# A change to a kernel

A Trainium2 kernel in Tile. Each change is traced through the code before it is run; then its result is given, and at the end why.

## The inputs

From the reference program:

~~~python
D_MODEL = 1024
BATCH = 1
SEQ = 1024
DEPTH = 1
DEC_BATCH = 8
DEC_SEQ = 16
PAST_LEN = 1024
CHUNK = 64
Q_BLOCK = 128
D_MIX = D_MODEL
HEAD_DIM = 64
SB_HEADS = D_MIX // (4 * HEAD_DIM)
SB_WIDTH = SB_HEADS * HEAD_DIM
FOX_HEADS = D_MIX // (4 * HEAD_DIM)
FOX_WIDTH = FOX_HEADS * HEAD_DIM
SSD_INNER = D_MIX - SB_WIDTH - FOX_WIDTH
SSD_HEAD_DIM = 64
SSD_HEADS = SSD_INNER // SSD_HEAD_DIM
SSD_GROUPS = 2
SSD_HEADS_PER_GROUP = SSD_HEADS // SSD_GROUPS
SSD_STATE = 128
SSD_CONV = 4
SSD_CHUNK = CHUNK
CONV_DIM = SSD_INNER + 2 * SSD_GROUPS * SSD_STATE
IN_SIZES = (SB_WIDTH, SB_WIDTH, SB_WIDTH, FOX_WIDTH, FOX_WIDTH, FOX_WIDTH, FOX_HEADS, SSD_INNER, CONV_DIM, SSD_HEADS)
N_IN = 3 * SB_WIDTH + 3 * FOX_WIDTH + FOX_HEADS + SSD_INNER + CONV_DIM + SSD_HEADS
MEM_LEN = 256
X_HEADS = 4
X_HEAD_DIM = D_MODEL // X_HEADS
D_FF = ((8 * D_MODEL + 3 * 256 - 1) // (3 * 256)) * 256
EPS = 1e-6
kernel_name = 'hybrid_sb_ssd_fox_stream_step'
~~~

The reference program's inputs, by name, type and shape:

~~~text
x_prompt: float32 [1, 1024, 1024]
x_sample: float32 [8, 16, 1024]
cache_sb_k: float32 [1, 8, 1024, 4, 64]
cache_sb_v: float32 [1, 8, 1024, 4, 64]
cache_fox_k: float32 [1, 8, 1024, 4, 64]
cache_fox_v: float32 [1, 8, 1024, 4, 64]
cache_fox_logf: float32 [1, 8, 1024, 4]
state_ssm: float32 [1, 8, 8, 64, 128]
state_conv: float32 [1, 8, 3, 1024]
cache_mem_k: float32 [1, 8, 256, 4, 256]
cache_mem_v: float32 [1, 8, 256, 4, 256]
mem_prompt: float32 [1, 256, 1024]
norm_mix_g: float32 [1, 1024]
w_in: float32 [1, 1024, 3084]
fox_b_f: float32 [1, 4]
conv_w: float32 [1, 4, 1024]
conv_b: float32 [1, 1024]
dt_bias: float32 [1, 8]
a_log: float32 [1, 8]
d_skip: float32 [1, 8]
ssd_norm_g: float32 [1, 512]
w_out: float32 [1, 1024, 1024]
norm_x_g: float32 [1, 1024]
mem_norm_g: float32 [1, 1024]
wq_x: float32 [1, 1024, 1024]
wk_x: float32 [1, 1024, 1024]
wv_x: float32 [1, 1024, 1024]
wo_x: float32 [1, 1024, 1024]
norm_ffn_g: float32 [1, 1024]
w_gate: float32 [1, 1024, 2816]
w_up: float32 [1, 1024, 2816]
w_down: float32 [1, 2816, 1024]
final_norm_g: float32 [1024]
~~~

## The kernel

This version passes the check below. Parts that the changes do not touch are left out, as marked.

~~~python
from contextlib import ExitStack, nullcontext
import concourse.bass as bass
import concourse.tile as tile
from concourse import mybir
from concourse.masks import make_identity
from concourse._compat import with_exitstack
F32 = mybir.dt.float32
F32R = mybir.dt.float32r
I32 = mybir.dt.int32
AF = mybir.ActivationFunctionType
ALU = mybir.AluOpType
AX = mybir.AxisListType.X
PSUM = bass.MemoryType.PSUM
DRAM = bass.MemoryType.DRAM
P = 128
D = 1024
KT = D // P
SEQ = 1024
DEC_B = 8
DEC_S = 16
PAST = 1024
T = SEQ + DEC_B * DEC_S
NBLK = T // P
CW = 384
GW = (256, 320)
GB = (0, 4, 9)
HT = T // 2
NCH = T // CW
DFF = 2816
NFT = DFF // P
EPS = 1e-6
NEG = -float(2.0 ** 100)
QS = 0.125
# ... lines 34 to 40 left out
GROUP = 4000
PIECE = 256
NL, NR = 3, 19
# ... lines 44 to 51 left out
C_SQ, C_SK, C_SV, C_FQ, C_FK, C_FV, C_Z, C_XBC, C_DT = 0, 256, 512, 768, 1024, 1280, 1540, 2052, 3076
def f32(x):
    return x.bitcast(F32)
@with_exitstack
def tile_hybrid_step(ctx: ExitStack, tc: tile.TileContext, a: dict):
    nc = tc.nc
    ACT, DVE, POOL, PE, SP = nc.scalar, nc.vector, nc.gpsimd, nc.tensor, nc.sync
    cst = ctx.enter_context(tc.tile_pool(name="cst", bufs=1))
    sm = ctx.enter_context(tc.tile_pool(name="sm", bufs=12))
    left, right, over, acts = (ctx.enter_context(ExitStack()) for _ in range(4))
# ... lines 62 to 68 left out
    ring = over.enter_context(tc.tile_pool(name="ring", bufs=3, side="right"))
# ... lines 70 to 72 left out
    pso = ctx.enter_context(tc.tile_pool(name="pso", bufs=PO_, space=PSUM))
# ... lines 74 to 76 left out
    def f_pool(name, bufs, side="left"):
        return tc.tile_pool(name=name, bufs=bufs, side=side, reuse_waits="tile")
# ... lines 79 to 81 left out
        return wsp.tile([P, T], dt, tag="ws", name="ws")
# ... lines 83 to 90 left out
    def pd():
        return ps_t(psd, "d")
    def pS():
        return ps_t(pss, "s")
    def pT():
        return ps_t(pst, "t")
    o_all = ps_t(pso, "o")
# ... lines 98 to 103 left out
    def pool_tt(out, in0, in1, op):
        for a0, a1 in pieces_of(out.shape[1]):
            POOL.tensor_tensor(out=out[:, a0:a1], in0=in0[:, a0:a1], in1=in1[:, a0:a1], op=op)
    def small(n, dt=F32):
        return sm.tile([P, 16], dt, tag="sm", name="sm")[:, :n]
    xm = act_t(F32)
    for i in range(2):
        SP.dma_start(out=xm[:, i * D:(i + 1) * D], in_=a["mem_prompt"][0, i * P:(i + 1) * P, :])
    rows = xc_t()
    for i, g in enumerate(("norm_mix_g", "norm_x_g", "norm_ffn_g", "mem_norm_g", "conv_b")):
        SP.dma_start(out=rows[8 * i:8 * i + 8, :P], in_=a[g][0].rearrange("(k p) -> k p", p=P))
    SP.dma_start(out=rows[40:72, :P], in_=a["conv_w"][0].rearrange("i (k p) -> (i k) p", p=P))
# ... lines 116 to 118 left out
        SP.dma_start(out=first_raw[-1].rearrange("p (k n) -> p k n", n=512),
                     in_=a["wk_x"][0][k0 * P:(k0 + 2) * P, 0:512].rearrange("(k p) n -> p k n", p=P))
# ... lines 121 to 124 left out
    mhalf = cst.tile([P, 1], F32, name="mhalf")
# ... lines 126 to 131 left out
        POOL.affine_select(out=t0[:, :P], in_=t0[:, :P], compare_op=op, fill=NEG, base=0,
                           pattern=[[-1, P]], channel_multiplier=1)
# ... lines 134 to 159 left out
        DVE.tensor_tensor(out=quad, in0=quad, in1=fold.unsqueeze(1).to_broadcast([P, 2, 16]), op=ALU.mult)
# ... lines 161 to 174 left out
        DVE.tensor_tensor(out=base[:, 96:128], in0=base[:, 224:256], in1=base[:, 256:288], op=ALU.max)
# ... lines 176 to 204 left out
    h_sc = dram([T, D], F32, "hsc")
    hid_sc = dram([NFT, P, T], F32, "hidsc")
    def rstd_of(ss, n, inv):
        v, r, t, r2 = small(n), small(n), small(n), small(n)
        POOL.tensor_scalar(v, ss, inv, EPS, ALU.mult, ALU.add)
        POOL.tensor_tensor(out=r, in0=v, in1=mhalf.to_broadcast([P, n]), op=ALU.pow)
        DVE.scalar_tensor_tensor(t, r, -0.5, r, ALU.mult, ALU.mult)
        DVE.tensor_tensor(out=t, in0=t, in1=v, op=ALU.mult)
        DVE.scalar_tensor_tensor(r2, t, 1.5, r, ALU.add, ALU.mult)
        return r2
    def norm_T(xs, g, hl, width, inplace=None):
        n = len(xs)
        xn = xs if inplace is not None else [ws_t() for _ in range(n)]
        ss = small(n)
        for i in range(n):
            ACT.activation(inplace if inplace is not None else xn[i][:, :D], xs[i], AF.Square,
                           accum_out=ss[:, i:i + 1])
# ... lines 222 to 225 left out
        hi, lo = hl()
# ... lines 227 to 234 left out
    def act_pair(width=CW):
        hi, lo = act_t(), act_t()
# ... lines 237 to 240 left out
    def split_into(hi, lo, raw, eng=POOL):
# ... lines 242 to 246 left out
    def split_unit(raw, n):
        hi, lo = unit_pair()
# ... lines 249 to 252 left out
    def w_unit(srcs, k0, nk, raw=None, pair=None, eng=POOL):
# ... lines 254 to 264 left out
        hi, lo = pair or unit_pair()
        for i, r in enumerate(raws):
            sl = slice(i * nk_ * n, (i + 1) * nk_ * n)
# ... lines 268 to 270 left out
    def mm3(out, ah, al, bh, bl, start, stop):
        PE.matmul(out, ah, bh, start=start, stop=False)
        PE.matmul(out, ah, bl, start=False, stop=False)
        PE.matmul(out, al, bh, start=False, stop=stop)
    def together(emits):
        with tc.high_priority(GROUP):
            first = emits[0]()
# ... lines 278 to 314 left out
    def x_rows(blk, c0=0, n=D):
# ... lines 316 to 333 left out
        DVE.tensor_tensor(out=y, in0=y, in1=t, op=ALU.mult)
        DVE.tensor_tensor(out=q, in0=y, in1=y, op=ALU.mult)
# ... lines 336 to 345 left out
        for _ in g:
            pass
    def weave(main, fill, n, key=None):
        for _ in main:
# ... lines 350 to 354 left out
    def norm_in(c):
        xs = []
# ... lines 357 to 360 left out
        def hl():
# ... lines 362 to 364 left out
    def split(hi, lo, src, scale=None):
# ... lines 366 to 371 left out
    def consume_qk(i, nb, scale, pk=None, sk=None):
        def consume(c, ps):
            hl = [sg_t(F32R)[:, :CW] for _ in range(2)]
# ... lines 375 to 395 left out
    def proj_v(m, c0, pv, sv, extra=0):
# ... lines 397 to 412 left out
        for t, i, x0, x1 in ((qs, iq, 0, 1), (kh, ik, 0, 0), (kl, ik, 1, 1)):
# ... lines 414 to 416 left out
        SP.dma_start(out=vt, in_=v_sc[m][0:SEQ, h * 64:(h + 1) * 64].rearrange("(k p) d -> p k d", p=P))
# ... lines 418 to 420 left out
        for c0, w, emit in pieces:
# ... lines 422 to 433 left out
        for c0, w, fk in fkb:
            ACT.activation(sp[:, c0:c0 + w], fk, AF.Identity, bias=fq, scale=-1.0)
        for i, (c0, w, emit) in enumerate(pieces):
# ... lines 437 to 451 left out
            (DVE if e == "D" else POOL).tensor_scalar(s, s, mx[:, 5:6], None, ALU.mult)
        return sp
    def prompt_rows(m, qs, kh, kl, qb, fcb=None, fq=None):
# ... lines 455 to 457 left out
        for c0 in range(0, n, 512):
            w = min(512, n - c0)
            def emit(ps, c0=c0, w=w):
                q = qs[:, qb * P:(qb + 1) * P]
                last = c0 + w == n
# ... lines 463 to 470 left out
    def prompt_av(h, qp, w0, w1, vt, kt_row):
# ... lines 472 to 483 left out
        for k0 in range(0, nk // 2, 2):
            n = min(2, nk // 2 - k0)
            pfs = [weights_T(k0 + i) for i in range(n)]
            def one(i, j, start):
                last = k0 + i == nk // 2 - 1
                q_, sl = (slice(P, 256), slice(256, 384)) if last and j else (slice(0, 256), slice(j * 256, j * 256 + 256))
# ... lines 490 to 495 left out
        hl = sg_t(F32R).rearrange("p (x t) -> p x t", x=2)[0:64]
# ... lines 497 to 505 left out
        SP.dma_start(out=f32(mix_sc[kt_row, :, r0:r0 + 64, qp * 256:(qp + 1) * 256]).rearrange("x d t -> d x t"),
                     in_=f32(hl))
    def sg2_t(dt=F32):
        return ptp.tile([P, 256], dt, tag="so", name="so", bufs=4)
    def prompt_units(m, h, fcb_of=None):
# ... lines 511 to 515 left out
        def row(qb):
            load()
            qs, kh, kl, _ = env["st"]
# ... lines 519 to 550 left out
        SP.dma_start(out=a["p_fox_logf"][0, 0].rearrange("(k p) h -> p k h", p=P), in_=lf[:, 0:8, :])
        SP.dma_start(out=a["s_fox_logf"][0].rearrange("b q h -> (b q) h"), in_=lf[:, 8, :])
        lp, tri = sg_t(), sg_t()
        SP.dma_start(out=lp[:, :256], in_=a["cache_fox_logf"][0].rearrange("b (c k) h -> (b c) (k h)", k=64))
        triu, ones, before = (tri[:, i * P:(i + 1) * P] for i in range(3))
        POOL.memset(tri[:, :384], 1.0)
        POOL.affine_select(out=triu, in_=triu, compare_op=ALU.is_ge, fill=0.0, base=0, pattern=[[1, P]],
                           channel_multiplier=-1)
        b3 = before.rearrange("p (b t) -> p b t", t=16)
        POOL.affine_select(out=b3, in_=b3, compare_op=ALU.is_ge, fill=0.0, base=-1, pattern=[[16, 8], [1, 16]],
                           channel_multiplier=-1)
        POOL.affine_select(out=b3, in_=b3, compare_op=ALU.is_ge, fill=0.0, base=0, pattern=[[-16, 8], [0, 16]],
                           channel_multiplier=1)
# ... lines 564 to 573 left out
        for hf in range(2):
# ... lines 575 to 578 left out
        SP.dma_start(out=fc_sc, in_=fr[0:4, :SEQ])
# ... lines 580 to 585 left out
        for out, src in ((x8, lf[:, 8, :]), (t8, tot)):
# ... lines 587 to 593 left out
        DVE.tensor_tensor(out=lp[:, 256:512].rearrange("p (h k) -> p h k", h=4),
                          in0=lp[:, 256:512].rearrange("p (h k) -> p h k", h=4),
                          in1=tp[:, 0:4].unsqueeze(2).to_broadcast([P, 4, 64]), op=ALU.add)
# ... lines 597 to 599 left out
        DVE.tensor_tensor(out=n8, in0=n8, in1=tp[:32, 32:48], op=ALU.add)
        SP.dma_start(out=fs_sc.rearrange("h b (c k) -> (b c) h k", k=64),
                     in_=lp[:, 256:512].rearrange("p (h k) -> p h k", h=4))
        SP.dma_start(out=fn_sc, in_=n8)
        yield
        y8 = sg2_t()
        DVE.tensor_tensor(out=y8[0:32, :P].rearrange("p (b t) -> p b t", t=DEC_S),
                          in0=n8.unsqueeze(1).to_broadcast([32, 8, DEC_S]),
                          in1=bmask32.unsqueeze(2).to_broadcast([32, 8, DEC_S]), op=ALU.mult)
# ... lines 609 to 614 left out
        SP.dma_start(out=t[:, :SEQ], in_=fc_sc[h:h + 1, :].to_broadcast([P, SEQ]))
# ... lines 616 to 656 left out
        SP.dma_start(out=sct, in_=a["state_conv"][0].rearrange("b i c -> (b i) c"))
# ... lines 658 to 666 left out
        def f(blk, ps):
            t, zt = sg2_t(), sg_t()
            gate(zt[:, :256], ps[:, :256], t, 0.5)
            SP.dma_start(out=z_sc[blk * P:(blk + 1) * P, n * 256:(n + 1) * 256], in_=zt[:, :256])
            if n == 0:
                DVE.tensor_tensor(out=dts[:, blk, :], in0=ps[:, 256:264], in1=hb[:, 4:12], op=ALU.add)
# ... lines 673 to 679 left out
    def mem_proj(xm, aux):
        mh, ml = act_pair(256)
        drain(norm_T([xm[:, i * D:(i + 1) * D] for i in range(2)], g_mem, lambda: (mh, ml), 256, xm[:, 2 * D:]))
# ... lines 683 to 685 left out
        for n, (w, j, k0, sc, out) in enumerate(work):
# ... lines 687 to 692 left out
            for i in range(2):
                for k in range(2):
                    sl = slice(i * P, (i + 1) * P)
# ... lines 696 to 703 left out
    def decode_units(m):
        ck = (a["cache_sb_k"], a["cache_fox_k"])[m][0].rearrange("b k h d -> b k (h d)")
        cv = (a["cache_sb_v"], a["cache_fox_v"])[m][0].rearrange("b k h d -> b k (h d)")
# ... lines 707 to 764 left out
        def av(p, w, hold):
# ... lines 766 to 785 left out
            for hf in range(2):
                raws = []
                for b2 in range(2):
                    raw = ring.tile([P, 1056], F32, tag=("wh", "wl")[b2], name="vr")
# ... lines 790 to 804 left out
            hl = sg2_t(F32R)[:, :128].rearrange("p (n x t) -> p n x t", n=2, x=2)
# ... lines 806 to 810 left out
    def ssd_gen():
# ... lines 812 to 821 left out
        SP.dma_start(out=gB, in_=a["ssd_norm_g"].to_broadcast([P, 512]))
        ACT.activation(gB, gB, AF.Copy, scale=0.5)
        POOL.memset(sc[:, 1024:1544], 1.0)
        POOL.affine_select(out=triu, in_=triu, compare_op=ALU.is_ge, fill=0.0, base=0, pattern=[[1, P]],
                           channel_multiplier=-1)
        bt3 = btri.rearrange("p (b t) -> p b t", t=DEC_S)
        bo3 = bones.rearrange("p (b t) -> p b t", t=DEC_S)
        POOL.affine_select(out=bt3, in_=bt3, compare_op=ALU.is_ge, fill=0.0, base=0,
                           pattern=[[DEC_S, DEC_B], [1, DEC_S]], channel_multiplier=-1)
        POOL.affine_select(out=bt3, in_=bt3, compare_op=ALU.is_ge, fill=0.0, base=0,
                           pattern=[[-DEC_S, DEC_B], [0, DEC_S]], channel_multiplier=1)
# ... lines 833 to 839 left out
        DVE.tensor_tensor(out=av.rearrange(d3, h=8), in0=dts,
                          in1=negA.unsqueeze(1).to_broadcast([P, NBLK, 8]), op=ALU.mult)
# ... lines 842 to 852 left out
        DVE.tensor_tensor(out=te, in0=ps[:, 128:200], in1=acum, op=ALU.subtract)
# ... lines 854 to 858 left out
        at = sg2_t()
        DVE.tensor_copy(at[:72, :P], ps[:72, :P])
        SP.dma_start(out=ac_sc, in_=at[:72, :P])
# ... lines 862 to 885 left out
        def prepare(i, A, B):
            xT, br, zt, Bn, cb, xn, xd, xe, xD = views(A, B)
            hs = slice(8 * i, 8 * i + 8)
# ... lines 889 to 918 left out
                (DVE if CBE[g] == "D" else POOL).tensor_tensor(out=b3, in0=b3, in1=cb[:, g * P:(g + 1) * P].unsqueeze(1).to_broadcast([P, 4, P]),
                                  op=ALU.mult)
        def states(i, A, B, t1):
            xT, br, zt, Bn, cb, xn, xd, xe, xD = views(A, B)
            hs = slice(8 * i, 8 * i + 8)
# ... lines 924 to 935 left out
            else:
                hs_, cps = [], []
                for g, t in enumerate(st8):
# ... lines 939 to 941 left out
                    cv = bass.AP(cp.tensor, cp.offset, [list(cp.ap[0]), [144, 8], [1, 16]])
# ... lines 943 to 946 left out
                for hf in range(2):
# ... lines 948 to 955 left out
                    for b in range(4):
# ... lines 957 to 960 left out
                        h0 = sg_t()
                        ACT.copy(h0, tp)
                        for g in range(2):
                            PE.matmul(yo[:, g * 256:(g + 1) * 256], cps[g][:, bb * P:(bb + 1) * P],
                                      h0[:, g * 256:(g + 1) * 256], start=bb == 0 and g == 0, stop=bb == 7,
                                      skip_group_check=True)
# ... lines 967 to 980 left out
        def outputs(i, A, B, t1):
# ... lines 982 to 988 left out
            ss = small(1)
# ... lines 990 to 992 left out
        def write(i, t1):
# ... lines 994 to 996 left out
            hi, lo = t1.bitcast(F32R), sg_t(F32R)
# ... lines 998 to 1001 left out
        order, last = [8, 0, 1, 2, 3, 4, 5, 6, 7], None
        A, nxt = load(order[0]), None
        B = act_t(F32)
# ... lines 1005 to 1012 left out
        for n, i in enumerate(order):
# ... lines 1014 to 1033 left out
            last = (i, t1)
            if n == 8:
                final.append(lambda: write(i, t1))
            if n < 8:
# ... lines 1038 to 1040 left out
                A, B = A1, B1
# ... lines 1042 to 1052 left out
    first = dense_T(w_in, uc, [(C_SQ, consume_qk(0, 0, QS)), (C_SQ + P, consume_qk(1, 1, QS)),
                               (C_SK, consume_qk(2, 0, None, p_k[0], s_k[0]))])
    drain(first)
    drain(dense_T(w_in, uc, [(C_SK + P, consume_qk(3, 1, None, p_k[0], s_k[0]))]))
    drain(proj_v(0, C_SV, p_v[0], s_v[0]))
    def fill_s():
# ... lines 1059 to 1065 left out
        for o in ORD:
            if o == "z1":
                for hd in range(4):
                    tc.keep_in_program_order(
                        SP.dma_start(out=fs4.rearrange("(b h) i k -> b h i k", h=4)[:, hd],
                                     in_=fs_sc[hd].unsqueeze(1).to_broadcast([DEC_B, 4, PAST])))
# ... lines 1072 to 1076 left out
            elif o == "dt":
# ... lines 1078 to 1081 left out
    def mixed(m, at, fc, nxt):
        heads = [prompt_units(m, h, fc) for h in range(4)]
        loads = [load for _, load in heads[1:]] + [nxt]
        out = []
        for h, (units, _) in enumerate(heads):
            for i, (rows, av) in enumerate(units):
                if i == 3 and loads[h]:
                    rows = [lambda f=rows[0], load=loads[h]: (load(), f())[1]] + rows[1:]
                out.append((rows, av))
        for i, u in reversed(list(enumerate(decode_units(m)))):
            out.insert(at[i], u)
        return out, heads[0][1]
    h = []
    def more_h(n):
        for b in range(len(h), min(len(h) + n, NBLK)):
            h.append(st_t(F32) if b < 8 else xc_t()[:, :D])
            SP.dma_start(out=h[b], in_=x_rows(b))
    u1, load1 = mixed(1, AT1, fcb_of, lambda: more_h(HN))
    u0, _ = mixed(0, AT0, None, load1)
# ... lines 1101 to 1108 left out
    acc = 0.0
    for k, _ in enumerate(pipeline(u0, LAG0, u1, LAG1)):
        acc += RATE[1] if done[0] else RATE[0]
        while acc >= 1.0:
            with hp("ssd" if done[0] else "dense"):
                next(fill, None)
            acc -= 1.0
    def add_rows(w, k0, rows, h, ahead=0):
        for j in range(2):
            units = [w_unit([(w, j * 512, 512)], k0 + k, 2) for k in (0, 2)]
            sl = slice(j * 512, (j + 1) * 512)
            ps = {}
            def half(blk, k0):
                if k0 == 0:
                    ps[blk] = (pd, pS)[blk % 2]()
                for k in (k0, k0 + 1):
                    hi, lo = rows(k, blk)
                    wh, wl = units[k // 2]
                    mm3(ps[blk], hi, lo, wh[:, k % 2, :], wl[:, k % 2, :], k == 0, k == 3)
                if k0:
                    DVE.tensor_tensor(out=h[blk][:, sl], in0=h[blk][:, sl], in1=ps.pop(blk), op=ALU.add)
            for blk in range(NBLK + ahead):
                if blk < NBLK:
                    half(blk, 0)
                    yield
                if blk >= ahead:
                    half(blk - ahead, 2)
                    yield
    def pair_of(t):
        return [t(F32R) for _ in range(2)]
    def finish_rows(w, k0, rows, h, homes, after, n):
        units = [[w_unit([(w, j * 512, 512)], k0 + k, 2, pair=pair and pair_of(pair), eng=eng)
                  for k, (pair, eng) in zip((0, 2), homes[2 * j:])] for j in range(2)]
        todo = []
        def behind():
            while todo:
                yield from todo.pop(0)
        run = iter(())
        for blk in range(NBLK):
            for j in range(2):
                ps = (pd, pS)[j]()
                for k in range(4):
                    hi, lo = rows(k, blk)
                    wh, wl = units[j][k // 2]
                    mm3(ps, hi, lo, wh[:, k % 2, :], wl[:, k % 2, :], k == 0, k == 3)
                sl = slice(j * 512, (j + 1) * 512)
                with tc.high_priority(100):
                    DVE.tensor_tensor(out=h[blk][:, sl], in0=h[blk][:, sl], in1=ps, op=ALU.add)
                for _ in range(n):
                    if next(run, 0) == 0:
                        run = behind()
            todo.append(after(blk))
        drain(run)
        drain(behind())
    def load_rows(src, k):
        out = []
        for x in range(2):
            t = ws_t(F32R) if x < 1 or k < 3 else act_t()[:, :T]
            out.append(t)
        for c0, c1 in ((0, T),) if k < SPL else ((0, SEQ), (SEQ, T)):
            for x in range(2):
                SP.dma_start(out=f32(out[x][:, c0:c1]), in_=f32(src[k, x, :, c0:c1]))
# ... lines 1171 to 1173 left out
    def load_chunk(t, src, c, k0, nk=4):
        for x in range(2):
            SP.dma_start(out=f32(t[:, x, 0:nk]),
                         in_=f32(src[k0:k0 + nk, x, :, c * CW:(c + 1) * CW]).rearrange("k p t -> p k t"))
# ... lines 1178 to 1185 left out
    for _ in range(12):
        next(ho, None)
    final[0]()
    ch = [chunk_t() for _ in range(NCH)]
    for c in range(NCH):
# ... lines 1191 to 1193 left out
    def normed_x(blk):
        def hl():
            uc.append(act_pair())
            return uc[-1]
        if blk % 3 == 2:
            yield from norm_T(h[blk - 2:blk + 1], g_x, hl, CW)
    finish_rows(a["w_out"][0], 4, chunk_rows(ch), h, [(None, POOL), (None, POOL), (ws_t, POOL), (xc_t, POOL)], normed_x, 2)
    for b in range(NBLK):
        SP.dma_start(out=h_sc[b * P:(b + 1) * P, :], in_=h[b])
# ... lines 1203 to 1207 left out
    def put_streams(x, src):
        dst = zq[:, x, :]
        dst = bass.AP(dst.tensor, dst.offset, [list(dst.ap[0]), [64, 4], [48, 2], [1, 16]])
        return dst, src.rearrange("p (i e t) -> p i e t", e=2, t=DEC_S)
    def x_query(hd, out):
        qh = [st_t() for _ in range(2)]
        ql = [st_t() for _ in range(2)]
        qs = sg2_t().rearrange("p (d t) -> p d t", d=2)
        out.extend((qh, ql, qs))
        def job(db):
            def consume(c, ps):
                n = CW if c < 2 else 256
                hi, lo, src = qh[db][:, c * CW:c * CW + n], ql[db][:, c * CW:c * CW + n], ps[:, :n]
                ACT.activation(hi, src, AF.Copy, scale=XQS)
                DVE.scalar_tensor_tensor(lo, src, XQS, f32(hi), ALU.mult, ALU.subtract)
# ... lines 1223 to 1227 left out
    def x_softmax(ps, n, pr):
        mx, su = small(2 * n), small(2 * n)
        DVE.tensor_reduce(out=mx[:, 0:n], in_=ps, op=ALU.max, axis=AX)
        DVE.tensor_scalar(mx[:, n:2 * n], mx[:, 0:n], -1.0, None, ALU.mult)
        for i in range(n):
            ACT.activation(pr[:, i * 256:(i + 1) * 256], ps[:, i, :], AF.Exp, bias=mx[:, n + i:n + i + 1],
                           accum_out=su[:, i:i + 1])
# ... lines 1235 to 1239 left out
    def x_mem(hd):
        mkn = sg_t().rearrange("p (m c) -> p m c", m=2)
        mv3 = sg_t().rearrange("p (m c) -> p m c", m=2)
        for t, src in ((mkn, mk_sc), (mv3, mv_sc)):
            SP.dma_start(out=t, in_=src[:, hd * 256:(hd + 1) * 256].rearrange("(m p) c -> p m c", p=P))
        kt = xcp.tile([P, 1056], F32R, tag="xc", name="kt")[:, :1024].rearrange("p (x d m) -> p x d m", x=2, d=2)
        vt = xcp.tile([P, 1056], F32R, tag="xc", name="vt")[:, :1024].rearrange("p (x m c) -> p x m c", x=2, m=2)
        tp = pT()
# ... lines 1248 to 1251 left out
        ACT.copy(kt[:, 0], tv)
        DVE.tensor_tensor(out=kt[:, 1], in0=tv, in1=f32(kt[:, 0]), op=ALU.subtract)
        ACT.copy(vt[:, 0], mv3)
        DVE.tensor_tensor(out=vt[:, 1], in0=mv3, in1=f32(vt[:, 0]), op=ALU.subtract)
        return kt, vt
    direct = []
    def x_out(hd, po, c0, n):
        if hd == 3:
            for db in range(2):
                for c in range(NCH):
                    b0, b1 = max(c0, c * CW), min(c0 + n, (c + 1) * CW)
                    if b0 < b1:
                        hi, lo = (direct[c][:, x, 2 + db, b0 - c * CW:b1 - c * CW] for x in range(2))
                        split(hi, lo, po[db][:, b0 - c0:b1 - c0])
            return
        hi, lo = pt_t()[:, :2 * n], pt_t()[:, :2 * n]
        for db in range(2):
            split(hi[:, db * n:(db + 1) * n], lo[:, db * n:(db + 1) * n], po[db])
        for x, src in enumerate((hi, lo)):
            SP.dma_start(out=f32(o_sc[2 * hd:2 * hd + 2, x, :, c0:c0 + n]).rearrange("k p t -> p k t"),
                         in_=f32(src).rearrange("p (k t) -> p k t", k=2))
    def x_prompt(hd, q):
        qh, ql, _ = q
        kt, vt = x_mem(hd)
        def scores(t):
            ps = pS()
            for i in range(2):
                sl = slice((2 * t + i) * P, (2 * t + i + 1) * P)
                for db in range(2):
                    mm3(ps[:, i * 256:(i + 1) * 256], qh[db][:, sl], ql[db][:, sl], kt[:, 0, db, :], kt[:, 1, db, :],
                        db == 0, db == 1)
            return x_softmax(ps.rearrange("p (i m) -> p i m", i=2), 2, pt_t(F32))
        def values(t, pr):
            tp = pT()
# ... lines 1286 to 1290 left out
            ACT.copy(ph, tp)
            DVE.tensor_tensor(out=pl, in0=tp, in1=f32(ph), op=ALU.subtract)
            po = [pO() for _ in range(2)]
            for db in range(2):
                for mb in range(2):
                    sl = slice(mb * 256, (mb + 1) * 256)
                    mm3(po[db], vt[:, 0, mb, db * P:(db + 1) * P],
                        vt[:, 1, mb, db * P:(db + 1) * P], ph[:, sl], pl[:, sl], mb == 0, mb == 1)
# ... lines 1299 to 1309 left out
    def x_sample(hd, q):
# ... lines 1311 to 1313 left out
        def mem_rows(src, b0):
            raw = ws_t()
            rv = raw[:, :1024].rearrange("p (b m c) -> p b m c", b=2, m=2)
            for b in range(2):
                SP.dma_start(out=rv[:, b], in_=src[(b0 + 2 * b) * 256:(b0 + 2 * b + 1) * 256, hd * 256:(hd + 1) * 256]
                             .rearrange("(m p) c -> p m c", p=P))
            return rv
        def products(ps, e, moving):
            together([lambda i=i, x=x, b=2 * i + e: PE.matmul(
                ps[32 * i:32 * i + 32, :256], zq[:, x, 32 * b:32 * b + 32], moving(i, x),
                start=e == 0 and x == 1, stop=e == 1 and x == 0) for x in (1, 0) for i in (3, 0, 1, 2)])
        ps = pS()
        for e in range(2):
            kfs = []
            for i0 in (0, 2):
                rv = mem_rows(cmk, 2 * i0 + e)
                kf = ring.tile([P, 1056], F32, tag=("wh", "wl")[i0 // 2], name="kf")
                for b in range(2):
                    tp = pT()
# ... lines 1333 to 1336 left out
                    (DVE.tensor_copy if b else ACT.copy)(kf[:, b * 512:(b + 1) * 512], tp)
                kfs.append(kf)
                if i0:
                    products(ps, e, lambda i, x: kfs[i // 2][:, i % 2 * 512 + x * 256:i % 2 * 512 + (x + 1) * 256])
                yield
        pr = x_softmax(ps[:, :256].rearrange("p (i m) -> p i m", i=1), 1, sg_t())
        tp = pT()
        for mb in range(2):
            PE.transpose(tp[:, mb * P:(mb + 1) * P], pr[:, mb * P:(mb + 1) * P], ident)
        for mb in range(2):
            (DVE.tensor_copy if mb else ACT.copy)(*put_streams(mb, tp[:, mb * P:(mb + 1) * P]))
        yield
        po = pS()
        for e in range(2):
            rvs = [mem_rows(cmv, e), mem_rows(cmv, 4 + e)]
            yield
            products(po, e, lambda i, x: rvs[i // 2][:, i % 2, x, :])
            yield
        on = sg_t()
        ACT.copy(on[:, :256], po[:, :256])
        tp = pT()
        for db in range(2):
            PE.transpose(tp[:, db * P:(db + 1) * P], on[:, db * P:(db + 1) * P], ident)
        x_out(hd, (tp[:, 0:P], tp[:, P:2 * P]), SEQ, P)
        yield
    def both(hd, q):
        p, smp = x_prompt(hd, q), x_sample(hd, q)
        for _ in range(10):
            with hp("xp"):
                next(p, None)
            with hp("xs"):
# ... lines 1368 to 1377 left out
    def reload_h(n):
        for b in range(len(h), n):
            h.append(st_t(F32) if b < 8 else xc_t()[:, :D])
            SP.dma_start(out=h[b], in_=h_sc[b * P:(b + 1) * P, :])
    acts.close()
    act0 = left.enter_context(f_pool("act0", 3))
    act1 = over.enter_context(f_pool("act1", 3, "right"))
    first = [chunk_t(act0) for _ in range(NCH)]
    direct.extend(chunk_t(act1) for _ in range(NCH))
    def loads():
        for c in range(NCH):
            load_chunk(first[c], o_sc, c, 0)
            yield
        for c in range(NCH):
            load_chunk(direct[c], o_sc, c, 4, 2)
            yield
        for b in range(4):
            reload_h(b + 1)
            yield
    smp, prm, ld = x_sample(3, q), x_prompt(3, q), loads()
    for _ in range(X0):
        next(smp, None)
    for n, _ in enumerate(prm):
        for _ in range(XS):
            next(smp, None)
        if n >= X1:
            for _ in range(XL):
                next(ld, None)
    drain(ld)
    reload_h(NBLK)
    ho = add_rows(a["wo_x"][0], 0, chunk_rows(first), h)
# ... lines 1409 to 1418 stand in the diff
    def slot(dt=F32):
        turn[0] += 1
        p, tag = slots[-1] if turn[0] % (NL + NR) < NR else slots[0]
        return p.tile([P, HT], dt, tag=tag, name=tag)
    n_raw, more_raw = [0], [False]
    def raw2_t():
        n_raw[0] += 1
        if more_raw[0] and n_raw[0] % 5 > 1:
            return up.tile([P, 2 * 2 * GW[1]], F32, tag="u", name="u")[:, :D]
        return rawp.tile([P, D], F32, tag="raw", name="raw")
    wg, wu, wd = a["w_gate"][0], a["w_up"][0], a["w_down"][0]
    def load_gu(kt):
        out = []
        for w in (wg, wu):
            t = raw2_t()
            SP.dma_start(out=t.rearrange("p (k n) -> p k n", n=P),
                         in_=w[:, kt * P:(kt + 1) * P].rearrange("(k p) n -> p k n", p=P))
            out += [t[:, 0:512], t[:, 512:1024]]
        return out
    def hi_lo(src, n, eng, pair=None):
        hi, lo = pair or (slot(F32R)[:, :n], slot(F32R)[:, :n])
        ACT.copy(hi, src)
        if eng is POOL:
            pool_tt(lo, src, f32(hi), ALU.subtract)
        else:
            eng.tensor_tensor(out=lo, in0=src, in1=f32(hi), op=ALU.subtract)
        return hi, lo
    def sub(out, x, y):
        DVE.tensor_tensor(out=out, in0=x, in1=y, op=ALU.subtract)
    def left_factors(kt, eng, pair=lambda: None):
        a11, a12, a21, a22 = load_gu(kt)
        yield hi_lo(a11, 512, eng, pair())
        yield hi_lo(a12, 512, eng, pair())
        s1 = slot()[:, :512]
        DVE.tensor_tensor(out=s1, in0=a21, in1=a22, op=ALU.add)
        sub(a21, a11, a21)
        sub(a11, s1, a11)
        yield hi_lo(a11, 512, eng, pair())
        yield hi_lo(s1, 512, eng, pair())
        yield hi_lo(a21, 512, eng, pair())
        yield hi_lo(a22, 512, eng, pair())
        sub(a12, a12, a11)
        yield hi_lo(a12, 512, eng, pair())
    B = {}
    def b_tiles(g):
        pool = bstack.enter_context(f_pool(f"bp{g}", 1))
        for two in (("11", "21"), ("T1",), ("T4", "22"), ("T2", "T3")):
            t = [pool.tile([P, len(two), 4, GW[g]], F32R, tag=f"b{two[0]}{x}{g}", name=f"b{two[0]}{x}{g}") for x in range(2)]
            B[two, g] = t
            for i, n in enumerate(two):
                B[n, g] = [x[:, i] for x in t]
    def transposed(b0, n, kps):
        u = up.tile([P, 2 * 2 * GW[1]], F32, tag="u", name="u")
        u = u[:, :len(kps) * n * 256].rearrange("p (j e q c) -> p j e q c", j=2, e=2, c=n * 64)
        ks = [(j, q, kp + 4 * j) for q, kp in enumerate(kps) for j in range(2)]
# ... lines 1474 to 1476 left out
        for o in range(0, n, 4):
            m = min(4, n - o)
            per = 4 // m
            for i in range(0, len(ks), per):
                tp = pT()
                for x, (j, q, k) in enumerate(ks[i:i + per]):
                    for b in range(m):
                        PE.transpose(tp[:, (x * m + b) * P:(x * m + b + 1) * P], h[b0 + o + b][:, k * P:(k + 1) * P], ident)
                for x, (j, q, k) in enumerate(ks[i:i + per]):
                    into(tp[:, x * m * P:(x + 1) * m * P], j, q, k, o, m)
        return u
    def right_factors(g, b0, n, kps, u):
        kk, cc = slice(kps[0], kps[-1] + 1), slice((b0 - GB[g]) * 64, (b0 - GB[g] + n) * 64)
        def put(two, src):
            hi, lo = (t[:, :, kk, cc] for t in B[two, g])
            ACT.copy(hi, src)
            sub(lo, src, f32(hi))
# ... lines 1494 to 1500 left out
        sub(u[:, 0], u[:, 1, 1:2].to_broadcast(list(u[:, 0].shape)), u[:, 0])
# ... lines 1502 to 1510 left out
    def scaled(blk):
        if blk in (1, 3, 5, 7, 8):
            xs = h[(blk - 1) // 2 * 2:blk + 1] if blk < 8 else h[8:]
            b0, n = blk + 1 - len(xs), len(xs)
            ss, s2 = small(n), small(2 * n)
            for i, x in enumerate(xs):
                SP.dma_start(out=h_sc[(b0 + i) * P:(b0 + i + 1) * P, :], in_=x)
                for j in range(2):
                    ACT.activation(raw_t()[:, :512], x[:, j * 512:(j + 1) * 512], AF.Square,
                                   accum_out=s2[:, j * n + i:j * n + i + 1])
            DVE.tensor_tensor(out=ss, in0=s2[:, 0:n], in1=s2[:, n:2 * n], op=ALU.add)
            r = rstd_of(ss, n, 1.0 / D)
            yield
            for i, x in enumerate(xs):
# ... lines 1525 to 1531 left out
        if blk == 5:
            for _ in range(4):
                ahead.append(next(now))
                yield
    finish_rows(a["wo_x"][0], 4, chunk_rows(direct), h, [(None, POOL), (xc_t, POOL), (None, POOL), (None, DVE)], scaled, 3)
    over.close()
# ... lines 1538 to 1540 left out
    us.append(transposed(4, 5, (3,)))
    ACOL = (0, 256)
    def gate_up(kt, groups, factor, banks, t, step):
        px, py, pz, pv = banks
        g1, g2, u1, u2 = t
        c0 = ACOL[groups[0]] if len(groups) == 1 else 0
        def at(x, g):
            return x[:, ACOL[g] - c0:ACOL[g] - c0 + GW[g]]
        def copy_of(out, ps, g):
            ACT.copy(at(out, g), ps[g][:, :GW[g]])
        def plus(out, x, ps, g, op=ALU.add):
            DVE.tensor_tensor(out=at(out, g), in0=at(x, g), in1=ps[g][:, :GW[g]], op=op)
        def hidden(e, gt, ut):
# ... lines 1554 to 1557 left out
            SP.dma_start(out=hid_sc[kt].rearrange("p (b e t) -> p e b t", e=2, t=64)[:, e, b0:b1],
                         in_=gt[:, :n].rearrange("p (b t) -> p b t", t=64))
        plan = [(px, "11", True, False, lambda g: copy_of(g1, px, g)),
# ... lines 1561 to 1563 left out
                (px, "T3", False, True, lambda g: (copy_of(u1, px, g), plus(u2, u1, pz, g))),
                (pv, "T4", True, True, lambda g: plus(u1, u1, pv, g, ALU.subtract)),
                (pz, "22", False, True, lambda g: plus(g2, g2, pz, g))]
        for i, (dst, n, start, stop, then) in enumerate(plan):
            ah, al = factor(i)
            for g in groups:
                bh, bl = B[n, g]
                for k in range(4):
                    ka = slice(k * P, (k + 1) * P)
                    for m, (x, y) in enumerate(((ah, bh), (ah, bl), (al, bh))):
                        PE.matmul(dst[g][:, :GW[g]], x[:, ka], y[:, k, :], start=start and k == 0 and m == 0,
                                  stop=stop and k == 3 and m == 2, skip_group_check=True)
                if then:
                    then(g)
            step(i)
            if i == 5:
                hidden(0, g1, u1)
        hidden(1, g2, u2)
    def lazy(made, gen):
        def factor(i):
            while len(made) <= i:
                made.append(next(gen))
            return made[i]
        return factor
    def quarter_tiles():
        t = tmp.tile([P, 4 * GW[0]], F32, tag="tmp", name="tmp")
        return [t[:, x * GW[0]:(x + 1) * GW[0]] for x in range(4)]
    def banks_of(a, b):
        return [[x, x] for x in (a(), b(), a(), b())]
    def rest():
        for kp in range(1, 4):
            yield from right_factors(1, 4, 5, (kp,), us[kp])
    rgt = rest()
    f1, f0, f2 = [], [], []
    def step0(i):
        if i % 2 == 0:
            next(rgt, None)
        if len(ahead) < 7:
# ... lines 1602 to 1608 stand in the diff
    def step1(i):
        next(rgt, None)
        if len(f1) < 7:
            f1.append(next(gen1))
    f1.extend(next(gen1) for _ in range(2))
    gate_up(1, [0], lazy(f1, gen1), banks_of(pd, pS), quarter_tiles(), step1)
    drain(rgt)
    more_raw[0] = True
    now = left_factors(0, POOL)
    gate_up(1, [1], lazy(f1, gen1), [[x, x] for x in (pT(), pT(), pT(), o_all)], [slot() for _ in range(4)],
            lambda i: f0.append(next(now)))
    now = left_factors(2, POOL)
    gate_up(0, [1], lazy(f0, None), banks_of(pd, pS), [slot() for _ in range(4)], lambda i: f2.append(next(now)))
    for kt in range(2, NFT):
        nxt, ahead = left_factors(kt + 1, POOL) if kt + 1 < NFT else iter(()), []
        gate_up(kt, [0, 1], lazy(f2, now), [[pd(), pd()], [pS(), pS()], [pT(), pT()], [pT(), o_all]],
# ... lines 1625 to 1703 stand in the diff
    ("p_fox_k", (1, 1, 1024, 4, 64)), ("p_fox_v", (1, 1, 1024, 4, 64)), ("p_fox_logf", (1, 1, 1024, 4)),
    ("p_ssm", (1, 1, 8, 64, 128)), ("p_conv", (1, 1, 3, 1024)),
    ("p_mem_k", (1, 1, 256, 4, 256)), ("p_mem_v", (1, 1, 256, 4, 256)),
    ("s_sb_k", (1, 8, 16, 4, 64)), ("s_sb_v", (1, 8, 16, 4, 64)),
    ("s_fox_k", (1, 8, 16, 4, 64)), ("s_fox_v", (1, 8, 16, 4, 64)), ("s_fox_logf", (1, 8, 16, 4)),
    ("s_ssm", (1, 8, 8, 64, 128)), ("s_conv", (1, 8, 3, 1024)),
]
def kernel(**inputs):
    import numpy as np
    import concourse.bacc as bacc
    from concourse.bass_utils import run_bass_kernel_spmd
    nc = bacc.Bacc("TRN2", target_bir_lowering=False, num_devices=1)
    arrays, aps = {}, {}
    for name, x in inputs.items():
        x = np.ascontiguousarray(x)
        arrays[name] = x
        aps[name] = nc.dram_tensor(name, x.shape, mybir.dt.from_np(x.dtype), kind="ExternalInput").ap()
    for name, shape in _OUTS:
        aps[name] = nc.dram_tensor(name, shape, F32, kind="ExternalOutput").ap()
    with tile.TileContext(nc, schedule_with_timeline_sim=True) as tc:
        tile_hybrid_step(tc, aps)
    r = run_bass_kernel_spmd(nc, [arrays], core_ids=[0])
    return tuple(r.results[0][name] for name, _ in _OUTS)
~~~

## The check

Each version is built for the chip and then run in the instruction-level simulator with its race detector on. The run must end, and the outputs must be finite and agree with the reference within bounds. A version can fail by a data race, a semaphore race, a deadlock, NaN or inf, wrong values, a read of memory that it has not written, or a refusal by the build. The simulator fills memory that was never written with NaN and refuses most reads of bytes that still belong to an earlier tile. Tile gives a tile its slot at its first write; tiles of one tag take their slots in the order in which the code first writes them, while other ready work may be reordered; a deadlock over slots is found when the kernel is built.

## Change 1, to the kernel above

~~~diff
--- before.py
+++ after.py
@@ -1409,10 +1409,11 @@
     weave(smp, ho, XH, "xh")
     drain(ho)
     left.close()
-    rawp = ctx.enter_context(f_pool("rawp", 2))
-    up = ctx.enter_context(f_pool("up", 3))
-    tmp = ctx.enter_context(f_pool("tmp", 1))
-    tlp = ctx.enter_context(f_pool("tlp", NL))
+    gstack, trs = (ctx.enter_context(ExitStack()) for _ in range(2))
+    rawp = gstack.enter_context(f_pool("rawp", 2))
+    up = gstack.enter_context(f_pool("up", 3))
+    tmp = gstack.enter_context(f_pool("tmp", 1))
+    tlp = gstack.enter_context(f_pool("tlp", NL))
     bstack = ctx.enter_context(ExitStack())
     slots = [(tlp, "tl")]
     turn = [0]
@@ -1602,7 +1603,7 @@
             ahead.append(next(now))
     gate_up(0, [0], lazy(ahead, now), banks_of(pd, pS), quarter_tiles(), step0)
     right.close()
-    trp = ctx.enter_context(f_pool("trp", NR, "right"))
+    trp = trs.enter_context(f_pool("trp", NR, "right"))
     slots.append((trp, "tr"))
     turn[0] = -1
     gen1 = left_factors(1, DVE)
@@ -1625,79 +1626,158 @@
                 [slot() for _ in range(4)], lambda i: ahead.extend([x for x in [next(nxt, None)] if x]))
         now, f2 = nxt, ahead
     bstack.close()
-    fin = ctx.enter_context(f_pool("fin", 1))
+    gstack.close()
+    trs.close()
+    HALF = [slice(j * 512, (j + 1) * 512) for j in range(2)]
+    NST = NFT // 2
+    wrp, arp, spp, wfp, afp, fin = (ctx.enter_context(f_pool(n, b)) for n, b in (
+        ("wrp", 2), ("arp", 2), ("spp", 2), ("wfp", 2), ("afp", 6), ("fin", 1)))
     gF = fin.tile([P, D], F32, tag="gF", name="gF")
     def load_late(out, src):
         tc.keep_in_program_order(SP.dma_start(out=out, in_=src))
-    banks = [pd, pd, pS, pS, pT, pT, pT, lambda: o_all]
-    HALF = [slice(j * 512, (j + 1) * 512) for j in range(2)]
-    def store_rows(b, j0, j1, y):
-        cl = slice(j0 * 512, j1 * 512)
+    def split_to(hi, lo, src):
+        ACT.copy(hi, src)
+        DVE.tensor_tensor(out=lo, in0=src, in1=f32(hi), op=ALU.subtract)
+    def blocks8(pool, tag):
+        t = pool.tile([P, 2048], F32, tag=tag, name=tag)
+        return t, lambda i, n=1: t[:, 256 * i:256 * (i + n)]
+    def down_right(j, s, whole):
+        t, at = blocks8(wrp, "dw")
+        SP.dma_start(out=t[:, 0:1024].rearrange("p (k c) -> p k c", k=2),
+                     in_=wd[2 * j * P:(2 * j + 2) * P, HALF[s]].rearrange("(k p) c -> p k c", p=P))
+        hi, lo = ([wfp.tile([P, 1024], F32R, tag=f"w{x}{i}", name=f"w{x}{i}") for i in range(2)] for x in "hl")
+        o = 0 if whole else 256
+        split_to(hi[0][:, o:], lo[0][:, o:], t[:, o:1024])
+        DVE.tensor_tensor(out=at(4, 2).rearrange("p (i c) -> p i c", i=2), in0=at(0).unsqueeze(1).to_broadcast([P, 2, 256]),
+                          in1=at(1, 2).rearrange("p (i c) -> p i c", i=2), op=ALU.subtract)
+        (POOL if whole else DVE).tensor_tensor(out=at(6), in0=at(2), in1=at(4), op=ALU.subtract)
+        POOL.tensor_tensor(out=at(7), in0=at(3), in1=at(6), op=ALU.subtract)
+        split_to(hi[1], lo[1], t[:, 1024:])
+        return [[x[i // 4][:, i % 4 * 256:i % 4 * 256 + 256] for i in range(8)] for x in (hi, lo)]
+    def down_left(j, g):
+        t, at = blocks8(arp, "da")
+        SP.dma_start(out=t[:, 0:1024].rearrange("p (k c) -> p k c", k=2),
+                     in_=hid_sc[2 * j:2 * j + 2, :, HALF[g]].rearrange("k p c -> p k c"))
+        for o, x, y, op in ((5, 0, 2, ALU.add), (4, 0, 1, ALU.subtract), (6, 5, 1, ALU.subtract), (7, 3, 6, ALU.subtract)):
+            POOL.tensor_tensor(out=at(o), in0=at(x), in1=at(y), op=op)
+        hi, lo = (afp.tile([P, 1792], F32R, tag=f"a{x}", name=f"a{x}") for x in "hl")
+        split_to(hi, lo, t[:, 256:])
+        return [[None] + [x[:, 256 * i:256 * i + 256] for i in range(7)] for x in (hi, lo)]
+    def down_sample(j):
+        t = spp.tile([P, 256], F32, tag="sr", name="sr")
+        SP.dma_start(out=t.rearrange("p (k c) -> p k c", k=2),
+                     in_=hid_sc[2 * j:2 * j + 2, :, SEQ:T].rearrange("k p c -> p k c"))
+        hi, lo = (spp.tile([P, 256], F32R, tag=f"s{x}", name=f"s{x}") for x in "hl")
+        split_to(hi, lo, t)
+        return hi, lo
+    PRODUCTS = ((1, 1, 2, 0), (3, 3, 0, 1), (7, 2, 0, 0), (2, 7, 1, 1), (5, 4, 1, 0), (6, 6, 2, 1), (4, 5, 3, 0))
+    def store_rows(b, c0, c1, y):
+        cl = slice(c0, c1)
         dst = a["y_prompt"][0, b * P:(b + 1) * P, cl] if b < 8 else a["y_sample"].rearrange("b q d -> (b q) d")[:, cl]
         SP.dma_start(out=dst, in_=y[:, cl])
-    def finish(b, x, acc):
-        for j in range(2):
-            DVE.tensor_tensor(out=x[:, HALF[j]], in0=x[:, HALF[j]], in1=acc[j], op=ALU.add)
-        y = fin.tile([P, D], F32, tag="y", name="y", bufs=4)
+    x, var = {}, {}
+    def squares(b, s):
         ss = small(1)
-        ACT.activation(y, x, AF.Square, accum_out=ss)
-        r = rstd_of(ss, 1, 1.0 / D)
-        DVE.scalar_tensor_tensor(y, x, r, gF, ALU.mult, ALU.mult)
-        store_rows(b, 0, 2, y)
-    def finish_by_halves(b, x):
-        y = fin.tile([P, D], F32, tag="y", name="y", bufs=4)
-        v, r, t, r2 = small(2), small(1), small(1), small(1)
-        def half(j, acc):
-            ss = small(1)
-            DVE.tensor_tensor(out=x[:, HALF[j]], in0=x[:, HALF[j]], in1=acc, op=ALU.add)
-            ACT.activation(y[:, HALF[j]], x[:, HALF[j]], AF.Square, accum_out=ss)
-            if j == 0:
-                DVE.tensor_scalar(v[:, 0:1], ss, 1.0 / D, EPS, ALU.mult, ALU.add)
-                return
-            DVE.scalar_tensor_tensor(v[:, 1:2], ss, 1.0 / D, v[:, 0:1], ALU.mult, ALU.add)
-            POOL.tensor_tensor(out=r, in0=v[:, 1:2], in1=mhalf, op=ALU.pow)
-            DVE.scalar_tensor_tensor(t, r, -0.5, r, ALU.mult, ALU.mult)
-            DVE.tensor_tensor(out=t, in0=t, in1=v[:, 1:2], op=ALU.mult)
-            DVE.scalar_tensor_tensor(r2, t, 1.5, r, ALU.add, ALU.mult)
-            for q in range(2):
-                DVE.scalar_tensor_tensor(y[:, HALF[q]], x[:, HALF[q]], r2, gF[:, HALF[q]], ALU.mult, ALU.mult)
-                store_rows(b, q, q + 1, y)
-        return half
-    def products(ops, i, j, first, last):
-        hh, hl, ws = ops
-        mm3(acc[i][j], hh[:, i * P:(i + 1) * P], hl[:, i * P:(i + 1) * P], *ws[j], first, last)
-    for c in range(NCH):
-        acc = [[banks[(6 * c + 2 * i + j) % 8]() for j in range(2)] for i in range(3)]
-        held, n_held = [], 3 if c == NCH - 1 else 0
-        for f in range(NFT):
-            raw, hid = raw2_t(), slot()[:, :CW]
-            SP.dma_start(out=hid, in_=hid_sc[f][:, c * CW:(c + 1) * CW])
-            SP.dma_start(out=raw, in_=wd[f * P:(f + 1) * P, :])
-            if f == 8:
-                if c == 0:
+        ACT.activation(fin.tile([P, 512], F32, tag="junk", name="junk", bufs=2), x[b][:, HALF[s]], AF.Square, accum_out=ss)
+        if b not in var:
+            var[b] = small(2)
+            DVE.tensor_scalar(var[b][:, 0:1], ss, 1.0 / D, EPS, ALU.mult, ALU.add)
+        else:
+            DVE.scalar_tensor_tensor(var[b][:, 1:2], ss, 1.0 / D, var[b][:, 0:1], ALU.mult, ALU.add)
+    def scale_rows(b):
+        v = var[b][:, 1:2]
+        r, t, r2 = small(1), small(1), small(1)
+        POOL.tensor_tensor(out=r, in0=v, in1=mhalf, op=ALU.pow)
+        DVE.scalar_tensor_tensor(t, r, -0.5, r, ALU.mult, ALU.mult)
+        DVE.tensor_tensor(out=t, in0=t, in1=v, op=ALU.mult)
+        DVE.scalar_tensor_tensor(r2, t, 1.5, r, ALU.add, ALU.mult)
+        for sl in HALF:
+            DVE.scalar_tensor_tensor(x[b][:, sl], x[b][:, sl], r2, gF[:, sl], ALU.mult, ALU.mult)
+            store_rows(b, sl.start, sl.stop, x[b])
+    def combine(g, s, p, acc):
+        x0, x1 = (x[4 * g + 2 * r + p][:, HALF[s]] for r in range(2))
+        w, u2, u3 = (fin.tile([P, n], F32, tag=t, name=t, bufs=2) for t, n in (("cw", 512), ("cu", 256), ("cv", 256)))
+        DVE.tensor_tensor(out=x1, in0=x1, in1=acc[0], op=ALU.add)
+        ACT.copy(w[:, 256:], acc[2][:, 0:256])
+        DVE.tensor_tensor(out=u2, in0=w[:, 256:], in1=acc[2][:, 256:], op=ALU.add)
+        DVE.tensor_tensor(out=w[:, 0:256], in0=u2, in1=acc[1][:, 0:256], op=ALU.add)
+        DVE.tensor_tensor(out=x0, in0=x0, in1=acc[1], op=ALU.add)
+        DVE.tensor_tensor(out=u3, in0=u2, in1=acc[3][:, 0:256], op=ALU.add)
+        pool_tt(x1, x1, w, ALU.add)
+        for h0 in (0, 256):
+            POOL.tensor_tensor(out=x0[:, h0:h0 + 256], in0=x0[:, h0:h0 + 256], in1=u3, op=ALU.add)
+    def down_pass(g, s, steps, left, sample, after, held):
+        acc = [[f() for f in fs] for fs in ((pS, pS, pd, pd), (pT, pT, pT, lambda: o_all))]
+        opened = set()
+        def mms(n, out, p, b, ah, al, bh, bl, last):
+            for m, (l, r) in enumerate(((ah, bh), (ah, bl), (al, bh))):
+                PE.matmul(out, l, r, start=m == 0 and (p, b) not in opened, stop=last and m == 2, skip_group_check=True)
+                opened.add((p, b))
+        def product(n, ops, i, p):
+            ia, ib, b, hf = PRODUCTS[i]
+            (ah, al), (bh, bl) = ops[:2]
+            sl = slice(p * P, (p + 1) * P)
+            mms(n, acc[p][b][:, 256 * hf:256 * hf + 256], p, b, ah[ia][:, sl], al[ia][:, sl], bh[ib], bl[ib], n == NST - 1)
+        def sample_rows(n, ops):
+            (bh, bl), (sh, sl_) = ops[1:]
+            for k in range(2):
+                for hf in range(2):
+                    sl = slice(k * P, (k + 1) * P)
+                    mms(n, acc[hf][3][:, 256:], hf, 3, sh[:, sl], sl_[:, sl], bh[2 * k + hf], bl[2 * k + hf],
+                        n == NST - 1 and k == 1)
+        keep = []
+        for n, j in enumerate(steps):
+            if j not in left:
+                left[j] = down_left(j, g)
+            ops = (left[j], down_right(j, s, sample), down_sample(j) if sample else None)
+            after(n)
+            if n >= NST - held:
+                keep.append((n, ops))
+                continue
+            for i in range(7):
+                for p in range(2):
+                    product(n, ops, i, p)
+                if i == 2 and sample:
+                    sample_rows(n, ops)
+        if sample:
+            for hf in range(2):
+                xs = x[8][:, 512 * s + 256 * hf:512 * s + 256 * hf + 256]
+                DVE.tensor_tensor(out=xs, in0=xs, in1=acc[hf][3][:, 256:], op=ALU.add)
+        for p in range(2):
+            for i in (0, 5, 6, 4, 3, 1, 2):
+                for n, ops in keep:
+                    product(n, ops, i, p)
+            combine(g, s, p, acc[p])
+            if keep:
+                for r in range(2):
+                    squares(4 * g + 2 * r + p, s)
+                for r in range(2):
+                    scale_rows(4 * g + 2 * r + p)
+    todo = []
+    def rows_of(g, n):
+        def after(k):
+            if k == n:
+                for b in [4 * g + i for i in range(4)] + [8] * (g == 0):
+                    x[b] = fin.tile([P, D], F32, tag="h", name="h", bufs=6)
+                    load_late(x[b], h_sc[b * P:(b + 1) * P, :])
+                if g == 0:
                     load_late(gF, a["final_norm_g"].unsqueeze(0).to_broadcast([P, D]))
-                hs = [fin.tile([P, D], F32, tag="h", name="h", bufs=6) for _ in range(3)]
-                for i in range(3):
-                    load_late(hs[i], h_sc[(3 * c + i) * P:(3 * c + i + 1) * P, :])
-            hh, hl = hi_lo(hid, CW, DVE)
-            ops = (hh, hl, [hi_lo(raw[:, j * 512:(j + 1) * 512], 512, DVE) for j in range(2)])
-            if f >= NFT - n_held:
-                held.append(ops)
-                continue
-            for i in range(3):
-                for j in range(2):
-                    products(ops, i, j, f == 0, f == NFT - 1)
-        if not held:
-            for i in range(3):
-                finish(3 * c + i, hs[i], acc[i])
-            continue
-        for i in range(3):
-            half = finish_by_halves(3 * c + i, hs[i])
-            for j in range(2):
-                for n, ops in enumerate(held):
-                    products(ops, i, j, False, n == n_held - 1)
-                with tc.high_priority(GROUP) if i == 2 else nullcontext():
-                    half(j, acc[i][j])
+            elif todo and k % 2 == 0:
+                todo.pop(0)()
+        return after
+    def drop(left, steps):
+        return {j: left[j] for j in steps}
+    straight = list(range(NST))
+    mixed_order = [5, 6, 0, 7, 1, 8, 2, 9, 3, 10, 4]
+    for g, (s0, s1) in enumerate(((0, 1), (1, 0))):
+        left = {}
+        down_pass(g, s0, straight, left, True, rows_of(g, 5), 0)
+        todo.extend([lambda b=4 * g + i: squares(b, s0) for i in range(4)] + [lambda: squares(8, g)])
+        if g == 1:
+            todo.append(lambda: scale_rows(8))
+        down_pass(g, s1, mixed_order, drop(left, range(5, NST)), False, rows_of(g, -1), 3 if g else 0)
+        if g == 0:
+            todo.extend([lambda b=i: (squares(b, 1), scale_rows(b)) for i in range(4)])
 _OUTS = [
     ("y_prompt", (1, 1024, 1024)), ("y_sample", (8, 16, 1024)),
     ("p_sb_k", (1, 1, 1024, 4, 64)), ("p_sb_v", (1, 1, 1024, 4, 64)),
~~~

### Trace

1. The hunks.
- Hunk 1: `rawp`, `up`, `tmp`, `tlp` move from `ctx` to `gstack`; `gstack` and `trs` are new stacks, entered before `bstack`.
- Hunk 2: `trp` (tag "tr", right side) moves to `trs`.
- Hunk 3: closes `gstack` and `trs`; opens `wrp`, `arp`, `spp`, `wfp`, `afp`, `fin`; replaces the down projection with a seven-product scheme over the PSUM tiles of `pS`, `pd`, `pT`, `o_all`; adds tags dw, da, wh0/1, wl0/1, ah, al, sr, sh, sl, junk, cw, cu, cv, h; defers `squares` and `scale_rows` through `todo`.

2. Pool order. `rawp`..`tlp` open before the `bp{g}` pools of `bstack`, and `bstack.close()` precedes `gstack.close()`, so the left side unwinds in stack order. `trp` opens after `right.close()` and is the last right-side pool shown. No new line calls `slot()` or `raw2_t()`.

3. SBUF per partition. wrp 2×8 = 16 KiB; arp 16; spp 3×2×1 = 6; wfp 4×2×4 = 32; afp 2×6×7 = 84; fin: gF 4, h 24, junk 4, cw 4, cu 2, cv 2 = 40. The total is 194 KiB. The Trainium skill, SBUF — State Buffer, gives about 208 KiB usable, leaving 14 KiB for `cst` and `sm` (768 B of data). Most of the contents of `cst` are left out.

4. Right factors. Blocks 0..3 are B11, B12, B21, B22 (k, column half). at4 = B11−B12, at5 = B11−B21, at6 = B21−B11+B12, at7 = B22−at6. Index i maps to `x[i // 4]`. With `whole` false, block 0 of `hi[0]` stays unwritten. PRODUCTS uses ib in {1,3,2,7,4,6,5}, never 0, and `sample_rows`, the only reader of block 0, runs only when `whole` is true. The unwritten bytes have no reader.

5. Left factors. Blocks 0..3 are a0, a1 (k0, token halves) and a2, a3 (k1). at5 = a0+a2, at4 = a0−a1, at6 = a0+a2−a1, at7 = a3−at6. `t[:, 256:]` has 1792 columns, so list entry i is block i.

6. Algebra, with b0..b3 for the B blocks. Token half 0 is blocks 4g+p (`x0`), half 1 is 4g+2+p (`x1`).
- acc2.0 = a1b1; acc2.1 = at6·at6; acc0.1 = a3b3; acc0.0 = at7·b2; acc1.1 = a2·at7; acc1.0 = (a0+a2)(b0−b1); acc3.0 = (a0−a1)(b0−b2).
- u2 = a1b1 + (a0+a2−a1)(b2−b0+b1) = (a0+a2)(b2−b0+b1) + a1(b0−b2).
- w.0 = u2 + acc1.0 = (a0+a2)b2 + a1b0 − a1b2.
- x1.0 gains acc0.0 + w.0 = a3b2 + a1b0. x1.1 gains a3b3 + a1b1.
- u3 = u2 + acc3.0 = a2(b2−b0+b1) + a0b1.
- x0.0 gains acc1.0 + u3 = a0b0 + a2b2. x0.1 gains a2b3 − a2·at6 + u3 = a0b1 + a2b3.
All four equal the plain product.

7. PSUM flags. Each `acc[p][b]` is one bank with two column halves. `start` is set only on the first matmul into (p, b), and `opened` is fresh per pass. The Trainium skill, PSUM — Partial Sum Buffer, states that this works for disjoint columns: the later group finds its bits clear and overwrites. For bank 3, `sample_rows` at i = 2 opens it in columns 256:, and product 6 then overwrites 0:256 at n = 0. In passes without sample, `combine` reads only `acc[3][:, 0:256]`. Every DVE line has at most one PSUM input; POOL lines touch only `t`, `x`, `w`, `u3`, all in SBUF.

8. Sample rows. `acc[hf][3][:, 256:]` sums k = 0, 1 against block 2k+hf. g=0 covers s=0 and g=1 covers s=1, which match `squares(8, g)`.

9. afp slots (6). Pass 1 allocates j = 0..10. j=0..4 have readers only in pass 1; j=5..10 are kept. j=6 needs a free slot and j=0 frees one; j=10 takes the slot of j=4. Pass 2 runs 5, 6, new 0 (5 is released), 7, new 1, 8, new 2, 9, new 3, 10, new 4. The held steps are n = 8, 9, 10 (j = 3, 10, 4), three live tiles out of six.

10. wfp slots (2) against `held` = 3. In the last pass, `down_right` for n = 8, 9, 10 writes three tiles per tag before any held product is emitted. Held products run `for i ...: for n, ops in keep` inside `for p in range(2)`. The n=10 tile needs the slot of n=8 or n=9. Each of those is released only after its last product, at p=1. Can all n=8 products run before any n=10 product?
- For p=0, bank 2 half 0, the writes come as n=8, 9, 10, and i=5 (bank 2 half 1, n=8) follows the i=0, n=10 matmul on the same tile `acc[0][2]`.
- Within one i the outputs are identical bytes, so n=8, 9, 10 stay ordered. Across i the columns differ.
- Tags are per index. wh0 holds ib 1..3 (i = 0, 1, 2) and wh1 holds ib 4..7 (i = 3..6).
- wh0 of n=8 is read by i=0 (bank 2.0), i=1 (bank 0.1), i=2 (bank 0.0), for both p. By bytes, each n=8 product depends only on n=7 of its own half, so a scheduler free to reorder could run all n=8 products first and release the slot.
- Whether the tracker orders PE writes to disjoint halves of one bank tile is decisive. If it does, i=2 n=8 follows i=1 n=10 on `acc[p][0]`, which waits for the wh0 slot that i=2 n=8 holds while n=9 holds the other. That is a cycle. Tile tracks same-bank pairs, with queue order for two TensorE instructions. Queue order in program sequence is enough to close this cycle.
- The removed code held three sets from `slot()`, with 22 slots, so it never met this limit.

11. h slots (6). x0..x3 and x8 take five. At g=1, k=5 allocates x4..x7. The `todo` for b = 0..3 pops at k = 0, 2, 4, 6, so x3 finishes after the loads. x4 takes the free slot, and x5..x7 take those of x0..x2, which have already been emitted. Six suffice.

12. sm slots (12). `todo` has five entries after pass 1, popped at k = 0..8. Long-lived `var` tiles: var0..3 and var8; then var4..7 with var8 once 0..3 are scaled. In the last pass the six entries pop at k = 0, 2, .., 10. At most five `var` tiles plus four temporaries are live, under 12. Both squares precede every `scale_rows`.

13. Weighing. Values, flags, coverage and the other slot counts close. The open fault is step 10: three held weight sets against `wfp` with two slots, where both halves of bank 0 take wh0 readers in i-outer order. The printed order forms a cycle unless PE writes into separate halves of one bank may be reordered. The forecast is a slot deadlock found at build; space in step 3 ranks second.

Verdict before the run: it deadlocks (chance of passing: 35 in 100).

### Result

The version deadlocked.

~~~text
DeadlockException: Deadlock detected!
Tile wh0_21029 (needed by I-21033, InstTensorCopy from kernel.py::1639) is waiting for a slot of tag 'wh0' (without tag= or offset=, a tile's tag is its name) of pool 'wfp' (bufs=2); all of that tag's slots are held by wh0_20989, wh0_21006.
Tile wh1_21030 (needed by I-21038, InstTensorCopy from kernel.py::1639) is waiting for a slot of tag 'wh1' (without tag= or offset=, a tile's tag is its name) of pool 'wfp' (bufs=2); all of that tag's slots are held by wh1_20990, wh1_21007.
If the tiles on a line above must be live at the same time, raise bufs= for their tag or give some of them another tag.
  line 1803, in kernel: with tile.TileContext(nc, schedule_with_timeline_sim=True) as tc:
~~~

## Trying a fix

Step 10 found this: wh0_21029 and wh1_21030 are the third held set, while wh0_20989, wh0_21006 and wh1_20990, wh1_21007 fill `wfp`'s two slots. A third buffer costs 16 KiB, making step 3's 194 KiB 210, above 208; so `held` must fit two sets.

~~~diff
--- before.py
+++ after.py
@@ -1776,5 +1776,5 @@
         if g == 1:
             todo.append(lambda: scale_rows(8))
-        down_pass(g, s1, mixed_order, drop(left, range(5, NST)), False, rows_of(g, -1), 3 if g else 0)
+        down_pass(g, s1, mixed_order, drop(left, range(5, NST)), False, rows_of(g, -1), 2 if g else 0)
         if g == 0:
             todo.extend([lambda b=i: (squares(b, 1), scale_rows(b)) for i in range(4)])
~~~

Step n = 8 now multiplies inside the loop, so its weight slots free for n = 10, and only n = 9 and 10 are held, two sets in two slots. Space, PSUM starts and the final stop at n = 10 stay unchanged. The held left factors are two of six. What remains is a fault that the deadlock hid, such as bounds on the seven-product rounding or a wait around `todo`. Chance of passing: 84 in 100.

The patched version passed the check.

The patched version passed, which confirms that two held sets fit two slots and that the pools fit beside the left-out `cst` contents; it was not run on a chip. The patch cures the fault and gives up one held step of three. "must fit two sets" is too strong: trimming other tiles could make room for a third buffer, which no run tried. No other printed call passes a nonzero `held`.

## Why change 1 failed

The rule comes from the code and the build's message: a tile keeps its slot until its last access, here a product that reads it, so tiles of one tag that are live together cannot outnumber that tag's `bufs`. Before the change, the three held steps drew their factors from `slot()`, whose two tags offered `NL + NR` = 22 slots, so this limit was not met.

On a chip. The build stops while the instructions are being ordered, so no program exists and nothing reaches a chip.

The trace in hindsight. Step 10 decided it: three held weight sets against `wfp` with two slots per tag. The result settles the doubt in steps 10 and 13: the build did not move the n = 8 products ahead of the n = 10 ones. The message does not name the ordering edge. The space doubt of step 3, which rested on the left-out `cst` lines, is settled too, since the patched version opens the same pools.

Step 12's count of at most five `var` tiles holds: var0..3 are scaled in the pass before the last one creates var4..7 beside var8, and the patched version passes with them in `sm`. Step 7 is incomplete in "POOL lines touch only": the pow in `scale_rows` also touches `r`, `v` and `mhalf`, which are in SBUF too. Step 1 lists `h` among the added tags, but the removed code already had tag "h" in `fin` with `bufs=6`.

To carry over. When a change defers the readers of several loop trips to a later interleaved block, count the tiles of each tag that those trips hold at once and compare the count with that tag's `bufs`.
